# A change to a kernel

A Trainium2 kernel in raw Bass. Each change is traced through the code before it is run; then its result is given, and at the end why.

## The inputs

From the reference program:

~~~python
D_MODEL = 1024
BATCH = 1
SEQ = 512
DEPTH = 2
DEC_BATCH = 8
DEC_SEQ = 4
PAST_LEN = 2048
PAGE_SIZE = 128
SSM_GROUP = 16
N_GROUPS = D_MODEL // SSM_GROUP
SSM_STATE = 64
HEAD_DIM = 64
N_HEADS = D_MODEL // HEAD_DIM
N_KV_HEADS = 4
Q_PER_KV = N_HEADS // N_KV_HEADS
WINDOW = 128
NUM_BUCKETS = 32
MAX_DISTANCE = 128
D_FF = ((8 * D_MODEL // 3 + 127) // 128) * 128
CONV_WIDTH = 3
PLE_DIM = 256
N_A_LAYERS = DEPTH // 2
N_B_LAYERS = DEPTH - N_A_LAYERS
EPS = 1e-6
kernel_name = 'yoco_s5_swa_sink_convffn_step'
~~~

The reference program's inputs, by name, type and shape:

~~~text
x_prompt: float32 [1, 512, 1024]
x_sample: float32 [8, 4, 1024]
state_ssm_re: float32 [1, 8, 64, 64]
state_ssm_im: float32 [1, 8, 64, 64]
state_ffn_conv: float32 [2, 8, 2, 5632]
cache_k_win: float32 [8, 128, 4, 64]
cache_v_win: float32 [8, 128, 4, 64]
p_prompt: float32 [2, 1, 512, 256]
p_sample: float32 [2, 8, 4, 256]
g_mix: float32 [2, 1024]
g_ffn: float32 [2, 1024]
g_ple: float32 [2, 1024]
ssm_lam_re: float32 [1, 64, 64]
ssm_lam_im: float32 [1, 64, 64]
ssm_log_dt: float32 [1, 64]
ssm_b_re: float32 [1, 64, 64, 16]
ssm_b_im: float32 [1, 64, 64, 16]
ssm_c_re: float32 [1, 64, 16, 64]
ssm_c_im: float32 [1, 64, 16, 64]
ssm_d: float32 [1, 1024]
w_glu: float32 [1, 1024, 2048]
b_glu: float32 [1, 2048]
g_kv: float32 [1024]
w_k: float32 [1024, 256]
w_v: float32 [1024, 256]
k_norm: float32 [64]
w_q: float32 [1, 1024, 1024]
q_norm: float32 [1, 64]
sinks: float32 [1, 16]
w_o: float32 [1, 1024, 1024]
rel_bias: float32 [32, 16]
w_up: float32 [2, 1024, 5632]
conv_w: float32 [2, 3, 5632]
conv_b: float32 [2, 5632]
w_down: float32 [2, 2816, 1024]
w_ple_in: float32 [2, 256, 1024]
w_ple_gate: float32 [2, 1024, 1024]
~~~

## The kernel

This version passes the check below. Parts that the changes do not touch are left out, as marked.

~~~python
import math
from contextlib import ExitStack
import numpy as np
import concourse.bass as bass
from concourse import mybir
F32 = mybir.dt.float32
F32R = mybir.dt.float32r
I32 = mybir.dt.int32
ALU = mybir.AluOpType
ACT = mybir.ActivationFunctionType
AX_X = mybir.AxisListType.X
P = 128
D = 1024
KC = D // P
SEQ = 512
NSEQ = 8
STEPS = 4
NTOK = SEQ + NSEQ * STEPS
# ... lines 19 to 21 left out
CH = 8
NB = SEQ // CH
NU_ = NB + NSEQ
NC_ = NB + 2 * NSEQ
NBL = D // 16
PAIRS = 32
FQ = 4
CG = 16
FF = 2816
FC = FF // P
# ... lines 32 to 53 left out
V_GMIX, V_GFFN, V_GPLE, V_GKV, V_D, V_BGLU, V_KN, V_QN, V_N = 0, 16, 32, 48, 56, 64, 80, 81, 82
def constants():
# ... lines 56 to 75 left out
    for row in range(P):
        c[row, C_MSK + row % CG] = 1.0
# ... lines 78 to 80 left out
class Chain:
    def __init__(self, eng, sem):
        self.eng, self.sem, self.base, self.k, self.i, self.per = eng, sem, 0, 0, None, 0
# ... lines 84 to 86 left out
        at = self.base + self.k
# ... lines 88 to 91 left out
    def leave(self, turns):
        assert self.k == self.per, (self.k, self.per)
        self.base += turns * self.per
        self.k, self.i = 0, None
def build(nc, x_prompt, x_sample, state_ssm_re, state_ssm_im, state_ffn_conv, cache_k_win, cache_v_win,
# ... lines 97 to 101 left out
    with ExitStack() as ctx:
# ... lines 103 to 127 left out
        def sem(name):
            name, _ = shared(name)
            if name not in sems:
                sems[name] = ctx.enter_context(nc.semaphore(name))
            return sems[name]
# ... lines 133 to 136 left out
        ctx.enter_context(nc.sbuf_tensor("arena", [P, room // 4 - 8], F32))
        class Region:
            def __init__(self, at):
                self.at = at
            def __call__(self, name, shape, dt=F32):
                t = nc.alloc_sbuf_tensor_at(name, shape, dt, offset=self.at)
                self.at += (int(np.prod(shape[1:])) * 4 + 31) // 32 * 32
                assert self.at <= base + room - 32, (name, self.at - base - room)
# ... lines 145 to 153 left out
        spl_at = perm.at
        SPL = perm("SPL", [P, 2, 2, SLOT, P], F32R)
        wk_at = perm.at
# ... lines 157 to 161 left out
        VEC = perm("VEC", [P, V_N])
        CP = perm("CP", [P, 2, 4, FC * 2])
# ... lines 164 to 171 left out
        PC = nc.alloc_sbuf_tensor_at("PC", [P, PAIRS, 2, CH, CG], F32, offset=n_at)
        early = Region(n_at + 2 * PAIRS * CH * CG * 4)
        TAB = early("TAB", [P, 2, 1024])
        KKE = early("KKE", [P, KC // 2, 2 * CH - 1, CG])
        SSQ = early("SSQ", [P, CH])
        RST = early("RST", [P, CH])
        MSK = early("MSK", [P, CG])
        DG = early("DG", [P, KC, CG])
        DGV = early("DGV", [P, KC])
        assert early.at <= spl_at
# ... lines 182 to 188 stand in the diff
        assert scr.at <= wk_at
        DEC = nc.alloc_sbuf_tensor_at("DEC", [P, PAIRS, NB], F32, offset=wk_at)
        TV = nc.alloc_sbuf_tensor_at("TV", [P, 2, NSEQ, PAIRS], F32, offset=wk_at)
        Z = nc.alloc_sbuf_tensor_at("Z", [P, KC, 2, NTOK], F32R, offset=perm.at)
        XS = nc.alloc_sbuf_tensor_at("XS", [P, CH, D], F32, offset=perm.at)
        KT = [nc.alloc_sbuf_tensor_at("KT%d" % h, [P, KC // 2, 8, CH * CG], F32, offset=o) for h, o in
              ((0, perm.at + KC * NTOK * 4), (1, n_at))]
        BD = nc.alloc_sbuf_tensor_at("BD", [P, 2, PAIRS, 2 * CG], F32, offset=perm.at + KC * NTOK * 4 - 8192)
        BN = nc.alloc_sbuf_tensor_at("BN", [PAIRS, 2, P, CG], F32, offset=n_at)
        ph1 = Region(perm.at + 2 * KC * NTOK * 4)
        uz_at = ph1.at
        UZ = ph1("UZ", [P, NBL, NC_])
        ca_at = ph1.at
        CA = ph1("CA", [P, 2, PAIRS, CH + 1, CG])
        PR = ph1("PR", [P, PR_ROWS, PAIRS])
        h0_at = ph1.at
        H0 = ph1("H0", [P, 2, NSEQ, PAIRS])
        VSM = ph1("VSM", [P, 2, NSEQ, PAIRS])
        FS = ph1("FS", [P, 2, PAIRS])
# ... lines 208 to 213 stand in the diff
        VSO = nc.alloc_sbuf_tensor_at("VSO", [P, 2, 2, P], F32, offset=h0_at)
        stg = Region(uz_at)
        LAMS = stg("LAMS", [64, P])
        VECS = stg("VECS", [V_N, P])
        CPS = stg("CPS", [88, 4, P])
        STS = stg("STS", [P, 2, 2, P])
        LD2 = stg("LD2", [2, PAIRS])
        SEL = stg("SEL", [2, P])
        G2 = stg("G2", [2, PAIRS * CG])
        GS = stg("GS", [P, PAIRS * CG])
        SQJ = stg("SQJ", [P, D])
        assert stg.at <= uz_at + NBL * NC_ * 4
# ... lines 226 to 237 left out
        YS = yst("YS", [P, 4, D])
        YSS = yst("YSS", [32, D])
# ... lines 240 to 245 left out
        at = Region(perm.at)
# ... lines 247 to 267 left out
        PTR = ug("PTR", [P, 2, 2, 512])
        QC = ug("QC", [P, 2, P])
        QM = ug("QM", [P, 2, NSEQ, P])
        assert ug.at <= nl_at + KC * NTOK * 4
        PB0 = nc.alloc_sbuf_tensor_at("PB0", [P, 4, 256], F32, offset=perm.at + (2 * KC - 2) * NTOK * 4)
        ACC = ctx.enter_context(nc.psum_tensor("ACC", [P, 4, 512], F32))
        SS = ctx.enter_context(nc.psum_tensor("SS", [P, 2, 512], F32))
        MI = ctx.enter_context(nc.psum_tensor("MI", [P, 2, 512], F32))
        ZB = (MI[:], ACC[:, 2:4, :])
        ZH, ZL = Z[:, :, 0, :], Z[:, :, 1, :]
# ... lines 278 to 284 stand in the diff
            "(b c n) -> c b n", c=CG, n=TAPS) for h in range(2)]
        def by_chunk(row):
            return row.rearrange("p (h t) -> p h t", h=2)[:, :, 0:HP].rearrange("p h (c i) -> p h c i", i=CH)
        def by_sample(row):
            return row.rearrange("p (h t) -> p h t", h=2)[:, :, HP:HT].rearrange("p h (b t) -> p h b t", t=STEPS)
        def acc(u):
            return ACC[:, 2 * u:2 * u + 2, 0:HT]
        def halves(row):
            return row.rearrange("p (h t) -> p h t", h=2)
        UPB = ((ACC[:, 0:2, :], ACC[:, 2:4, :]), (SS[:, 0:2, :], MI[:, 0:2, :]))
# ... lines 295 to 307 left out
        def window(h0, h1, t0, rows, cols):
            at0 = 127 - t0
            v = flat[h0:h1, at0:at0 + rows * (BW - 1)].rearrange("h (t s) -> h t s", s=BW - 1)
            return v[:, :, 0:cols]
# ... lines 312 to 319 left out
        def head_rows(a):
            return slice(HD * a, HD * a + HD)
        def block_at(n):
            return HT * (n // 2) + P * (n % 2)
        def outputs_of(g, S2):
            if units[g] is None:
                return [((slice(4 * p2, 4 * p2 + 4), slice(HT * h + HP, HT * h + HT)),
# ... lines 327 to 329 left out
            return [((slice(4 * p2 + r0, 4 * p2 + r0 + 2), slice(block_at(n), block_at(n) + P)),
# ... lines 331 to 338 left out
        def _(sp):
            LOAD = [sem("load0"), sem("load1")]
            with nc.allow_non_contiguous_dma(reason="64 small elements"):
# ... lines 342 to 346 left out
                sp.dma_start(G2[:].rearrange("a (q c) -> a q c", c=CG),
                             g_mix[0].rearrange("(q a c) -> a q c", a=2, c=CG)).then_inc(sem("g_in"), 16)
            for r, src in enumerate((ssm_b_re, ssm_b_im)):
                sp.dma_start(BN[:, r], src[0].rearrange("(q a) s c -> q (a s) c", a=2)).then_inc(sem("b_in"), 16)
            sp.wait_ge(sem("x_pair2"), 16)
            for r, src in enumerate((ssm_c_re, ssm_c_im)):
                sp.dma_start(CN[:, r].rearrange("q a c s -> q (a c s)"),
                             src[0].rearrange("(q a) c s -> q (a c s)", a=2)).then_inc(sem("c_in"), 16)
            with nc.allow_non_contiguous_dma(reason="64 small elements"):
                sp.dma_start(MSK[:], consts[:, C_MSK:C_MSK + CG]).then_inc(sem("mask_in"), 16)
            for at0, src in ((V_GMIX, g_mix), (V_GFFN, g_ffn), (V_GPLE, g_ple)):
                sp.dma_start(VECS[at0:at0 + 16, :], src.rearrange("l (c p) -> (l c) p", p=P)).then_inc(sem("vec_in"), 16)
# ... lines 359 to 364 left out
            for r, src in enumerate((state_ssm_re, state_ssm_im)):
# ... lines 366 to 375 left out
            def stream(name, parts, begin=0):
# ... lines 377 to 384 left out
                if name == "glu":
                    for h in range(2):
                        sp.wait_ge(sem("kk_ready"), h + 1)
                        sp.dma_start(bias_rows.rearrange("h a n -> (h a n)")[P * TAPS * h:P * TAPS * (h + 1)].rearrange("(p n) -> p n", n=TAPS),
                                     KKE[:].rearrange("p f t c -> p (f t c)")).then_inc(sem("kk_out"), 16)
                        sp.wait_ge(sem("uz_made"), len(XG))
                        if h:
                            sp.wait_ge(sem("v_made"), KC // 2)
                        sp.wait_ge(sem("kk_out"), 16 * h + 16)
                        for f in range(KC // 2):
                            for j in range(CH):
                                at0 = ROW * f + CG * (CH - 1 - j)
# ... lines 397 to 402 stand in the diff
                else:
                    with sp.Fori(begin, n) as i:
                        turn(i, True)
            def up_parts(l):
                return lambda i, u: [(RAW[:, u, 0:KC, :], columns(w_up[l], i * P + FF * u))]
            def down_parts(l):
                return lambda i, u: [(RAW[:, u, 0:SLOT, :],
                                      w_down[l, SLOT * P * u:SLOT * P * (u + 1), :].rearrange("(k p) n -> p k n", p=P)[:, :, bass.ds(i * P, P)])]
            def ple_parts(l):
                return lambda i, u: [(RAW[:, u, 0:KC, :], columns(w_ple_gate[l], i * 2 * P + P * u)),
                                     (RAW[:, u, KC:KC + 2, :], columns(w_ple_in[l], i * 2 * P + P * u))]
            stream("glu", lambda i, u: [(RAW[:, u, 0:KC, :], columns(w_glu[0], (i + 1) * P + (D * (1 - u) - P)))])
# ... lines 415 to 452 left out
        def _(pool):
            chain = Chain(pool, sem("pool_chain"))
            LOAD = [sem("load0"), sem("load1")]
            PIN = nc.gpsimd
            PIN.memset(XS[64:NC_, 0:CH // 2, :], 0.0).then_inc(sem("xz_set"), 1)
# ... lines 458 to 466 left out
            PIN.memset(KKE[:, :, 0:CH - 1, :], 0.0).then_inc(sem("kz_set"), 1)
            pool.wait_ge(sem("kz_set"), 1)
            def powers(h):
                pairs = slice(PAIRS // 2 * h, PAIRS // 2 * h + PAIRS // 2)
                for at0, n, to, row in ((0, 1, 1, A_RE), (0, 2, 2, A2_RE), (0, 4, 4, A4_RE), (4, 1, 8, A4_RE)):
                    tab = [TAB[:, k, 0:PAIRS // 2 * n * CG].rearrange("p (q c) -> p q c", c=n * CG) for k in range(2)]
                    for o in range(2):
                        for k in range(2):
                            last = PIN.tensor_tensor(tab[k], CA[:, o ^ k, pairs, at0:at0 + n, :].rearrange("p q t c -> p q (t c)"),
                                                     PR[:, row + k, pairs].unsqueeze(2).to_broadcast([P, PAIRS // 2, n * CG]), ALU.mult)
# ... lines 477 to 486 stand in the diff
                w = A4_RE + 2 if lv == 0 else t - 3
                PIN.tensor_tensor(PR[:, X4:X4 + 2, :], PR[:, w:w + 2, :], PR[:, w:w + 2, :], ALU.mult)
                chain.link(PIN.tensor_tensor(PR[:, X6, :], PR[:, w, :], PR[:, w + 1, :], ALU.mult))
                PIN.tensor_tensor(PR[:, t, :], PR[:, X4, :], PR[:, X5, :], ALU.subtract)
                PIN.tensor_tensor(PR[:, t + 2, :], PR[:, X4, :], PR[:, X5, :], ALU.subtract)
                last = PIN.tensor_tensor(PR[:, t + 1, :], PR[:, X6, :], PR[:, X6, :], ALU.add)
                if lv < 5:
                    chain.link(last)
            last.then_inc(sem("turns_ready"), 1)
# ... lines 496 to 503 stand in the diff
            powers(1)
            pool.wait_ge(sem("h_ready"), KC)
            def split(name, i, u, kt, count):
                n = i * 2 + strip_of(name, u)
                hi, lo = SPL[:, u, 0, 0:kt, :], SPL[:, u, 1, 0:kt, :]
                pool.wait_ge(LOAD[u], (n - u) * 32 + 64)
                if count:
                    pool.wait_ge(sem("strip_done"), n - 1)
                PIN.tensor_tensor(TIC[:], EPSB[:], EPSB[:], ALU.add)
                PIN.tensor_scalar(hi, RAW[:, u, 0:kt, :], 1.0, 1.0, ALU.mult, ALU.mult).then_inc(sem("high_done"), 1)
                pool.wait_ge(sem("high_done"), n + 1)
                PIN.tensor_tensor(lo, RAW[:, u, 0:kt, :], hi.bitcast(F32), ALU.subtract).then_inc(sem("split_done"), 1)
            def sample_queries():
# ... lines 517 to 520 left out
                for p2 in range(2):
                    for h in range(2):
# ... lines 523 to 526 left out
                        for b in range(4):
                            at0 = (P + 16) * (4 * h + b)
                            last = PIN.tensor_scalar(flat_q[:, at0:at0 + 16].rearrange("p (r t) -> p r t", r=RQ), src[:, b],
                                                     1.0, 1.0, ALU.mult, ALU.mult)
                last.then_inc(sem("smp_placed"), 1)
            def scale(g):
# ... lines 533 to 538 left out
            for name, n in order:
# ... lines 540 to 543 left out
                if name == "wo":
                    split(name, 0, 0, kt, True)
                    for g in range(NU):
                        scale(g)
# ... lines 548 to 554 left out
        def _(pe):
# ... lines 556 to 566 left out
            for r in range(2):
                for c in range(CG):
                    last = tr(ACC[:, 2 + r, PAIRS * c:PAIRS * c + PAIRS], BN[:, r, :, c], IDN[0:PAIRS, 0:PAIRS])
            last.then_inc(sem("b_made"), 1)
            pe.wait_ge(sem("c_in"), 32)
            for r in range(2):
                for c in range(CG):
                    for a in range(2):
                        last = mm(ACC[64 * a:64 * a + 64, r, PAIRS * c:PAIRS * c + PAIRS], CN[:, r, a, c, :],
# ... lines 576 to 582 left out
            for m in range(KC):
                for jh in range(2):
# ... lines 585 to 588 left out
                    for j in range(4):
                        last = turn(XB[2 * (m % 2) + jh][:, NC_ * j:NC_ * j + NC_], XS[0:NC_, 4 * jh + j, P * m:P * m + P], NC_)
                    last.then_inc(sem("x_made"), 1)
            pe.wait_ge(sem("vec_in"), 160)
            pe.wait_ge(sem("x_turned"), 2 * KC)
            turn(ACC[:, 0, 0:V_N], VECS[:], V_N).then_inc(sem("vec_made"), 1)
            pe.wait_ge(sem("cp_in"), 128)
            for t in range(4):
                last = turn(ACC[:, 1, 88 * t:88 * t + 88], CPS[:, t, :], 88)
            last.then_inc(sem("cp_made"), 1)
            pe.wait_ge(sem("st_in"), 64)
            pe.wait_ge(sem("x_turned"), 2 * KC)
            for r in range(2):
                for h in range(2):
# ... lines 603 to 615 stand in the diff
                for h in range(2):
                    last = mm(SS[:, h, 0:HT], ONES[:], SQS[:, HT * h:HT * h + HT], start=True, stop=True)
                last.then_inc(sem(name + "_total"), 1)
            def turn_b(f):
                pe.wait_ge(sem("pc_ready"), f // 4 + 1)
                pe.wait_ge(sem("uz_done"), len(XG))
                for x in range(2):
                    if f:
                        pe.wait_ge(sem("bt_done"), 2 * f + x - 1)
                    for q in range(2):
                        for r in range(2):
                            at0 = P * (2 * q + r)
                            last = turn(MI[:, x, at0:at0 + P], PC[:, FQ * f + 2 * x + q, r].rearrange("p j c -> p (j c)"), P)
# ... lines 629 to 635 stand in the diff
                        for r in range(2):
                            pair = PAIRS // 2 * h + FQ * f + q
                            mm(out[32 * q:32 * q + 32, P * f:P * f + P], BD[:, r, pair, :],
                               CA[:, r, pair, 0:CH, :].rearrange("p t c -> p (t c)"), start=r == 0, stop=False,
                               skip_group_check=True)
                    last = mm(out[:, P * f:P * f + CG], IDN[:], DG[:, KC // 2 * h + f, :], start=False, stop=True,
                              skip_group_check=True)
                last.then_inc(sem("kk_made"), 1)
            def inputs(f):
                pe.wait_ge(sem("bt_done"), 2 * f + 2)
                if f:
                    pe.wait_ge(sem("v_taken"), f)
                    pe.wait_ge(sem("vsm_done"), f)
                else:
                    pe.wait_ge(sem("vec_done"), 2)
                for q in range(FQ):
                    for r in range(2):
                        for a in range(2):
                            rows = slice(64 * a, 64 * a + 64)
                            last = mm(ACC[rows, r, NU_ * q:NU_ * q + NU_],
                                      PC[:, FQ * f + q, r].rearrange("p j c -> p (j c)")[:, rows],
                                      UZ[:, 8 * f + 2 * q + a, NSEQ:NC_], start=True, stop=True, skip_group_check=True)
                last.then_inc(sem("v_made"), 1)
            def outputs(f):
                par = f % 2
                pe.wait_ge(sem("kt_in%d" % f), 16 * CH)
                if f:
                    pe.wait_ge(sem("y_taken"), f)
                else:
                    pe.wait_ge(sem("kk_taken"), 1)
                for q in range(FQ):
                    for a in range(2):
                        mm(SS[0:NU_, a, P * q:P * q + P], UZ[:, 8 * f + 2 * q + a, 0:NU_], KT[f // 4][:, f % 4, 2 * q + a, :],
# ... lines 669 to 674 stand in the diff
                            rows = slice(64 * a, 64 * a + 64)
                            last = mm(SS[0:NU_, a, P * q:P * q + P], HSV[rows, par, r, q, 0:NU_],
                                      CA[rows, r, FQ * f + q, 1:CH + 1, :].rearrange("p t c -> p (t c)"),
                                      start=False, stop=r == 1, skip_group_check=True)
                last.then_inc(sem("y_made"), 1)
            def turn_z(f):
                pe.wait_ge(sem("y_taken"), f + 1)
                if f >= 2:
                    pe.wait_ge(sem("z_split"), f - 1)
                if f == 1:
                    pe.wait_ge(sem("kk_taken"), 2)
                for i in range(CH):
                    last = turn(ZB[f % 2][:, i // 4, NU_ * (i % 4):NU_ * (i % 4) + NU_], ZTK[0:NU_, i, :], NU_)
                last.then_inc(sem("z_turned"), 1)
            turn_b(0)
            turn_b(1)
# ... lines 691 to 704 stand in the diff
                    if ready:
                        pe.wait_ge(sem(ready), k0 + k + 1 + before(ready))
                    for n, (w, x) in enumerate(((0, xh), (0, xl), (1, xh))):
                        for h in range(2):
                            last = mm(out[:, h, :], SPL[:, u, w, w0 + k, :], x[:, k0 + k, HT * h:HT * h + HT],
                                      start=start and k == 0 and n == 0, stop=stop and k == kt - 1 and n == 2)
                return last
            def strip(name, i, u, per=2):
                pe.wait_ge(sem("split_done"), i * per + (strip_of(name, u) + 1))
            def glu(i, between=(None, None)):
# ... lines 715 to 812 left out
            def ple(l):
# ... lines 814 to 828 left out
                def half_product(out, kt, w0, xh, xl, h):
                    for k in range(kt):
                        for n, (w, x) in enumerate(((0, xh), (0, xl), (1, xh))):
# ... lines 832 to 851 left out
                if l == 1:
# ... lines 853 to 863 left out
                    for m in range(KC - 1):
                        last = turn(ACC[0:32, m // 4, P * (m % 4):P * (m % 4) + P], HSMP[:, m, :], P)
# ... lines 866 to 875 left out
                    turn(ACC[0:32, m // 4, P * (m % 4):P * (m % 4) + P], HSMP[:, m, :], P).then_inc(sem("smp_turned"), 1)
# ... lines 877 to 933 left out
            S = ACC[:].rearrange("p (g a) (b n) -> p g (a b) n", g=2, b=2)
# ... lines 935 to 1043 left out
        def _(act):
            chain = Chain(act, sem("act_chain"))
            A = nc.scalar.activation
            def copy(out, in_, **kw):
                return A(out, in_, ACT.Copy, **kw)
# ... lines 1049 to 1056 left out
            def high_square(name, m, g0, dst, first=False):
# ... lines 1058 to 1060 left out
                gain = VEC[:, g0 + m:g0 + m + 1] if isinstance(m, int) else VEC[:, bass.ds(m + g0, 1)]
                A(dst[:, m, :], H[:, m, :], ACT.Copy, scale=gain).then_inc(sem(name + "_high"), 1)
                A(SQ, H[:, m, :], ACT.Square).then_inc(sem(name + "_sq"), 1)
            def root(name):
# ... lines 1065 to 1068 left out
                A(halves(RSTD[:]), SS[:, :, 0:HT], ACT.Sqrt, bias=EPSB[:], scale=1.0 / D).then_inc(sem(name + "_root"), 1)
            def high(name, of, g0, dst):
                with act.Fori(0, KC) as i:
                    act.wait_ge(sem(of + "_h"), i + 1 + before(of + "_h"))
                    A(dst[:, i, :], H[:, i, :], ACT.Copy, scale=VEC[:, bass.ds(i + g0, 1)]).then_inc(sem(name + "_high"), 1)
            chunks = x_prompt[0].rearrange("(c j) d -> c j d", j=CH)
            act.wait_ge(sem("lam_in"), 48)
            act.dma_start(XS[0:NSEQ, 0:STEPS, :], x_sample).then_inc(sem("x_in"), 16)
            act.dma_start(XS[NU_:NC_, STEPS:CH, :], x_sample).then_inc(sem("x_in"), 16)
            act.wait_ge(sem("xz_set"), 1)
            for i in range(4):
                act.dma_start(XS[NSEQ:NU_, 2 * i:2 * i + 2, :], chunks[:, 2 * i:2 * i + 2, :]).then_inc(sem("x_pair%d" % i), 16)
# ... lines 1081 to 1084 left out
            for j in range(CH):
# ... lines 1086 to 1089 left out
                junk = SQJ[0:NC_, :] if j % 2 else ZTK[0:NC_].rearrange("p i c -> p (i c)")
                A(junk, XS[0:NC_, j, :], ACT.Square, accum_out=SSQ[0:NC_, j:j + 1]).then_inc(sem("x_squared"), 1)
            act.wait_ge(sem("ones_set"), 1)
            act.wait_ge(sem("x_squared"), CH)
            A(RST[0:NC_, :], SSQ[0:NC_, :], ACT.Sqrt, bias=EPSB[0:NC_, :], scale=1.0 / D).then_inc(sem("rs_root"), 1)
            act.wait_ge(sem("c_made"), 1)
            for r in range(2):
                copy(CA[:, r, :, 0, :], ACC[:, r, :].rearrange("p (c q) -> p q c", q=PAIRS), scale=1.0 - 2.0 * r).then_inc(sem("c_turned"), 1)
            for m in range(KC):
                for jh in range(2):
                    act.wait_ge(sem("x_made"), 2 * m + jh + 1)
                    src = XB[2 * (m % 2) + jh][:, 0:4 * NC_].rearrange("p (j c) -> p j c", c=NC_)
                    if jh == 0:
                        copy(by_sample(H[:, m, :]), src[:, :, 0:NSEQ].rearrange("p t (h b) -> p h b t", h=2))
                    copy(by_chunk(H[:, m, :])[:, :, :, 4 * jh:4 * jh + 4],
                         src[:, :, NSEQ:NU_].rearrange("p j (h c) -> p h c j", h=2)).then_inc(sem("x_turned"), 1)
            act.wait_ge(sem("st_made"), 1)
            for r in range(2):
                copy(H0[:, r].rearrange("p b (h q) -> p h b q", h=2),
# ... lines 1109 to 1127 stand in the diff
                pairs = slice(PAIRS // 2 * h, PAIRS // 2 * h + PAIRS // 2)
                for a in range(2):
                    rows = slice(64 * a, 64 * a + 64)
                    last = copy(BD[rows, :, pairs, CG * a:CG * a + CG].rearrange("p r q c -> p q r c"), PC[rows, pairs, :, CH - 1, :])
                last.then_inc(sem("bd_ready"), 1)
                act.wait_ge(sem("bd_ready"), h + 1)
            def turned_b(f):
                for x in range(2):
                    act.wait_ge(sem("bt_made"), 2 * f + x + 1)
                    q0 = FQ * f + 2 * x
                    copy(PC[:, q0:q0 + 2].rearrange("p q r j c -> p (q r j c)"), MI[:, x, :]).then_inc(sem("bt_done"), 1)
            def kernels(h, src):
                act.wait_ge(sem("kk_made"), h + 1)
                if h:
                    act.wait_ge(sem("kk_out"), 16)
                act.wait_ge(sem("kz_set"), 1)
                copy(KKE[:, :, CH - 1:, :], src.rearrange("p (f t c) -> p f t c", f=KC // 2, c=CG)).then_inc(sem("kk_taken"), 1)
                act.wait_ge(sem("kk_taken"), h + 1)
                nc.scalar.activation(TIC2[:], EPSB[:], ACT.Copy).then_inc(sem("kk_ready"), 1)
            def mirror(k):
                act.wait_ge(sem("rot_made"), k + 1)
                c0 = NB // 2
                lo, hi = ((1, c0 // 2), (c0 // 2, c0))[k]
                for r in range(2):
                    last = copy(EROT[:, r, :, c0 - hi + 1:c0 - lo + 1], EROT[:, r, :, c0 + hi - 1:c0 + lo - 1:-1], scale=1.0 - 2.0 * r)
                    if k == 0:
                        copy(EROT[:, r, :, 0:1], PR[:, TURNS + 15 + r, :].unsqueeze(2), scale=1.0 - 2.0 * r)
                last.then_inc(sem("rot_done"), 1)
            def samples(f):
                act.wait_ge(sem("v_made"), f + 1)
                for r in range(2):
                    last = copy(VSM[:, r, :, FQ * f:FQ * f + FQ].rearrange("p b q -> p q b"),
                                ACC[:, r, 0:NU_ * FQ].rearrange("p (q c) -> p q c", c=NU_)[:, :, NB:NU_])
                last.then_inc(sem("vsm_done"), 1)
                if f >= 2:
                    act.wait_ge(sem("y_made"), f - 1)
                for r in range(2):
                    last = copy(HSV[:, f % 2, r, :, 0:NSEQ], H0[:, r, :, FQ * f:FQ * f + FQ].rearrange("p b q -> p q b"))
                last.then_inc(sem("h0_placed"), 1)
# ... lines 1167 to 1175 left out
            def gelu(f):
                act.wait_ge(sem("y_made"), f + 1)
                copy(FS[:, :, FQ * f:FQ * f + FQ], HSV[:, f % 2, :, :, NU_])
                if f:
                    act.wait_ge(sem("z_turned"), f)
                out = ZTK[0:NU_].rearrange("p i (q a c) -> p a q i c", a=2, c=CG)
                for a in range(2):
                    last = A(out[:, a], SS[0:NU_, a, :].rearrange("p (q i c) -> p q i c", q=FQ, i=CH), ACT.Gelu_apprx_tanh)
                last.then_inc(sem("y_taken"), 1)
            blocks_b(0)
            turned_b(0)
# ... lines 1187 to 1209 stand in the diff
            def load_ffn(l):
                c = sem("cst_in%d" % l)
                act.dma_start(CST[:], state_ffn_conv[l].rearrange("b k n -> (b k) n")).then_inc(c, 16)
                act.dma_start(PST[:, 0:4, :], p_prompt[l, 0].rearrange("(b p) d -> p b d", p=P)).then_inc(c, 16)
                act.dma_start(PST[0:32, 4, :], p_sample[l].rearrange("b t d -> (b t) d")).then_inc(c, 16)
            nc.scalar.activation(TIC2[:], EPSB[:], ACT.Sigmoid)
            def gate(i):
                act.wait_ge(sem("strip_done"), i * 2 + 1)
                act.wait_ge(sem("glu_taken1"), i)
                A(halves(SG), acc(0), ACT.Sigmoid, bias=VEC[:, bass.ds(i + (V_BGLU + KC), 1)]).then_inc(sem("glu_taken0"), 1)
            act.wait_ge(sem("strip_done"), 1)
            act.wait_ge(sem("z_split"), KC)
            A(halves(SG), acc(0), ACT.Sigmoid, bias=VEC[:, V_BGLU + KC:V_BGLU + KC + 1]).then_inc(sem("glu_taken0"), 1)
            high_square("n1", 0, V_GFFN, NH, True)
            act.wait_ge(sem("fs_out"), 1)
            for r, (dp, ds_) in enumerate(((ssm_re_p, ssm_re_s), (ssm_im_p, ssm_im_s))):
# ... lines 1226 to 1254 left out
            def up(l):
# ... lines 1256 to 1260 left out
                def taps(i, s_, u):
# ... lines 1262 to 1264 left out
                    copy(up_conv(s_, u), E[:, 2:2 + CONV], scale=CP[:, l, 3, bass.ds(ch, 1)]).then_inc(sem(name + "_newest"), 1)
                    copy(CT[:, ch, :].rearrange("p (j s) -> p j s", s=2),
                         E[:, TAIL0:TAIL0 + 54].rearrange("p (j s) -> p j s", s=6)[:, :, 0:2]).then_inc(sem(name + "_tail"), 1)
                def body(i, s_, end=False):
                    taps(i, s_, 0)
                    act.wait_ge(sem(name + "_cg"), i + 1 + before(name + "_cg"))
                    A(WK[:, 2, 0:CONV], up_conv(s_, 0), ACT.Silu, bias=CP[:, l, 0, bass.ds(i, 1)]).then_inc(sem(name + "_silu"), 1)
# ... lines 1272 to 1285 left out
            def down(l):
# ... lines 1287 to 1298 left out
                def high_square(m):
                    act.wait_ge(sem(norm + "_h"), m + 1 + before(norm + "_h"))
                    act.wait_ge(sem(norm + "_summed"), m + before(norm + "_summed"))
                    gain = VEC[:, g0 + m:g0 + m + 1] if isinstance(m, int) else VEC[:, bass.ds(m + g0, 1)]
                    A(NH[:, m, :], H[:, m, :], ACT.Copy, scale=gain).then_inc(sem(norm + "_high"), 1)
# ... lines 1304 to 1316 left out
            def ple(l):
# ... lines 1318 to 1325 left out
                def take_result(m, u):
                    act.wait_ge(sem("y_turned"), m + 1)
                    cols = slice(P * m, P * m + P) if isinstance(m, int) else bass.ds(m * P, P)
                    copy(YS[:, :, cols], SS[:, u, :].rearrange("p (b n) -> p b n", b=4)).then_inc(sem("y_done"), 1)
                def send(i):
                    act.wait_ge(sem("y_done"), i * 2 + 2)
                    cols = slice(2 * P * i, 2 * P * i + 2 * P) if isinstance(i, int) else bass.ds(i * 2 * P, 2 * P)
                    act.dma_start(y_prompt[0].rearrange("(b p) n -> p b n", p=P)[:, :, cols], YS[:, :, cols]).then_inc(sem("y_out"), 16)
# ... lines 1334 to 1367 left out
                else:
                    act.wait_ge(sem("smp_turned"), 1 + before("smp_turned"))
                    copy(YSS[:, 0:512], ACC[0:32, 0, :]).then_inc(sem("smp_out"), 1)
                    act.wait_ge(sem("y_done"), KC - 1)
                    for h in range(2):
                        act.wait_ge(sem("half_turned"), h + 1 + before("half_turned"))
                        copy(YS[:, 2 * h:2 * h + 2, D - P:D], SS[:, 1 - h, 0:2 * P].rearrange("p (b n) -> p b n", b=2)).then_inc(sem("half_out"), 1)
                        act.wait_ge(sem("half_out"), h + 1 + before("half_out"))
                        act.dma_start(y_prompt[0].rearrange("(b p) n -> p b n", p=P)[:, 2 * h:2 * h + 2, D - 2 * P:D],
                                      YS[:, 2 * h:2 * h + 2, D - 2 * P:D]).then_inc(sem("y_out"), 16)
# ... lines 1378 to 1399 left out
            def head_root(n):
# ... lines 1401 to 1403 left out
                A(halves(SG), SS[:, :, 0:HT], ACT.Sqrt, bias=EPSB[:], scale=1.0 / HD).then_inc(sem("head_root"), 1)
# ... lines 1405 to 1467 left out
            copy(YSS[:, 512:D], ACC[0:32, 1, :]).then_inc(sem("smp_out"), 1)
# ... lines 1469 to 1473 left out
        def _(dve):
# ... lines 1475 to 1478 left out
            cp = nc.vector.tensor_copy
# ... lines 1480 to 1485 left out
            nc.vector.memset(XS[0:NSEQ, CH // 2:CH, :], 0.0).then_inc(sem("xs_zero"), 1)
            dve.wait_ge(sem("lam_turned"), 1)
            cp(PR[:, LR:LR + 2, :].rearrange("p a q -> p (a q)"), SS[:, 0, 0:64])
            cp(pr(X0), SS[:, 0, 64:96]).then_inc(sem("lam_taken"), 1)
            dve.wait_ge(sem("lam_taken"), 1)
            INV = (720.0, 120.0, 24.0, 6.0, 2.0, 1.0)
            def step(n, out, x):
# ... lines 1493 to 1508 left out
                if n == 13:
                    return cp(pr(KI).bitcast(I32), pr(X1))
# ... lines 1511 to 1567 left out
            def squares(at0):
                T(PR[:, X4:X4 + 4, :], PR[:, at0:at0 + 4, :], PR[:, at0:at0 + 4, :], M_)
                return T(PR[:, Y0:Y0 + 2, :], PR[:, at0:at0 + 4:2, :], PR[:, at0 + 1:at0 + 4:2, :], M_)
            def sums(to):
                T(PR[:, to:to + 4:2, :], PR[:, X4:X4 + 4:2, :], PR[:, X4 + 1:X4 + 4:2, :], S_)
                return T(PR[:, to + 1:to + 4:2, :], PR[:, Y0:Y0 + 2, :], PR[:, Y0:Y0 + 2, :], A_)
# ... lines 1574 to 1593 left out
            cp(PA[:, 0:2, :], PR[:, F_RE:F_RE + 2, :])
            cp(PA[:, 2:8, :].rearrange("p (k x) q -> p k x q", x=2),
# ... lines 1596 to 1599 left out
            for r in range(2):
                last = T(BC[:, r], ACC[:, 2 + r, :].rearrange("p (c q) -> p q c", q=PAIRS), GS[:].rearrange("p (q c) -> p q c", c=CG), M_)
# ... lines 1602 to 1613 left out
            def steps(pairs, j0, n):
                return [PC[:, pairs, r, j0:j0 + n, :].rearrange("p q j c -> p q (j c)") for r in range(2)]
            both = slice(0, PAIRS)
            link(times_power(0, both, [BC[:, r] for r in range(2)], steps(both, 7, 1), CG))
            for h in range(2):
                pairs = slice(PAIRS // 2 * h, PAIRS // 2 * h + PAIRS // 2)
                link(times_power(2, pairs, steps(pairs, 7, 1), steps(pairs, 6, 1), CG))
                link(times_power(4, pairs, steps(pairs, 6, 2), steps(pairs, 4, 2), 2 * CG))
                if h == 0:
                    dve.wait_ge(sem("rs_root"), 1)
# ... lines 1624 to 1634 stand in the diff
            for lv in range(5):
                m = 2 ** lv
                c0 = NB // 2
                nq = min(PAIRS, 512 // m)
                eb = [x[:, 0:2 * nq * m].rearrange("p (o q c) -> p o q c", o=2, q=nq) for x in (TE[:], EA)]
                for g in range(PAIRS // nq):
                    pairs = slice(nq * g, nq * g + nq)
                    for r in range(2):
                        by = PR[:, TURNS + 3 * lv + r:TURNS + 3 * lv + r + 2, pairs].unsqueeze(3).to_broadcast([P, 2, nq, m])
                        last = T(eb[r], EROT[:, r, pairs, c0:c0 + m].unsqueeze(1).to_broadcast([P, 2, nq, m]), by, M_)
                    link(last)
                    T(EROT[:, 0, pairs, c0 + m:c0 + 2 * m], eb[0][:, 0], eb[1][:, 0], S_)
                    last = T(EROT[:, 1, pairs, c0 + m:c0 + 2 * m], eb[0][:, 1], eb[1][:, 1], A_)
                    if lv == 3:
                        last.then_inc(sem("rot_made"), 1)
                        dve.wait_ge(sem("rot_made"), 1)
# ... lines 1651 to 1656 stand in the diff
            dve.wait_ge(sem("dec_set"), 1)
            def scan(f):
                par = f % 2
                e = [EROT[:, j, FQ * f:FQ * f + FQ, :].unsqueeze(1).to_broadcast([P, 2, FQ, NB]) for j in range(2)]
                dve.wait_ge(sem("v_made"), f + 1)
                dve.wait_ge(sem("vsm_done"), f + 1)
                if f == 0:
                    dve.wait_ge(sem("rot_done"), 2)
                src = ACC[:, 0:2, 0:NU_ * FQ].rearrange("p r (q c) -> p r q c", c=NU_)[:, :, :, 0:NB]
                for j, dst in enumerate((T1, T2)):
# ... lines 1667 to 1713 left out
            def glu(i):
                dve.wait_ge(sem("strip_done"), i * 2 + 2)
                dve.wait_ge(sem("glu_taken0"), i + 1)
                bias = VEC[:, V_BGLU + i:V_BGLU + i + 1] if isinstance(i, int) else VEC[:, bass.ds(i + V_BGLU, 1)]
# ... lines 1718 to 1739 left out
            def low(name, m, g0, hi, lo):
                dve.wait_ge(sem(name + "_high"), m + 1 + before(name + "_high"))
                gain = VEC[:, g0 + m:g0 + m + 1] if isinstance(m, int) else VEC[:, bass.ds(m + g0, 1)]
# ... lines 1743 to 1751 left out
            def up(l):
# ... lines 1753 to 1759 left out
                def conv(i, s_, u):
# ... lines 1761 to 1768 left out
                    STT(C, E[:, 1:1 + CONV], CP[:, l, 2, bass.ds(ch, 1)], C, M_, A_).then_inc(sem(name + "_tap"), 1)
                    dve.wait_ge(sem(name + "_tap"), i * 2 + u + 1 + before(name + "_tap"))
                    STT(C, E[:, 0:CONV], CP[:, l, 1, bass.ds(ch, 1)], C, M_, A_).then_inc(sem(name + ("_cg", "_cv")[u]), 1)
                def body(i, s_):
# ... lines 1773 to 1776 left out
                    S, C, out, bias = WK[:, 2, :], up_conv(s_, 1), up_acc(s_, 0), CP[:, l, 0, bass.ds(i + FC, 1)]
# ... lines 1778 to 1807 left out
            def ple(l):
# ... lines 1809 to 1839 left out
                else:
                    m = KC - 1
                    for h in range(2):
                        half = slice(HT * h, HT * h + HT)
# ... lines 1844 to 1858 left out
            link(TS(VEC[:, V_QN:V_QN + 1], VEC[:, V_QN:V_QN + 1], HD ** -0.5, None, M_))
            def head(n):
# ... lines 1861 to 1863 left out
                STT(row, row, VEC[:, g:g + 1], SG, M_, M_).then_inc(sem("head_done"), 1)
            def sample_bias():
                dve.wait_ge(sem("sbt_in"), 16 * NSEQ * KVH)
                dve.wait_ge(sem("snk_in"), 32)
                link(cp(SBI[:, :, 0:P], SBT[:, :, 0:P]))
# ... lines 1869 to 1899 left out
            S = ACC[:].rearrange("p (g a) (b n) -> p g (a b) n", g=2, b=2)
            def slots(x):
                return x.rearrange("p (a j) -> p a j", a=2)
            def maxima(g):
# ... lines 1904 to 1908 left out
                for j in range(4):
# ... lines 1910 to 1914 left out
                    nc.vector.tensor_tensor_reduce(out=probs(g)[:, j, w0:w], in0=S[:, g % 2, j, w0:w], in1=bias, scale=1.0,
# ... lines 1916 to 1929 left out
            def rest(g):
                dve.wait_ge(sem("att_out"), g + 1)
                for where, src in outputs_of(g, SS):
                    last = cp(output_view(g, XQH, where), src)
# ... lines 1934 to 1958 left out
_OUTS = [(1, SEQ, D), (NSEQ, STEPS, D), (1, 1, 64, 64), (1, 1, 64, 64), (1, NSEQ, 64, 64), (1, NSEQ, 64, 64),
         (2, 1, 2, 2 * FF), (2, NSEQ, 2, 2 * FF), (1, WIN, KVH, HD), (1, WIN, KVH, HD), (NSEQ, WIN, KVH, HD),
         (NSEQ, WIN, KVH, HD)]
def kernel(**inputs):
# ... lines 1963 to 1966 left out
    for name in _INS + ['consts']:
        a = constants() if name == 'consts' else np.ascontiguousarray(inputs[name])
# ... lines 1969 to 1971 left out
    for i, shape in enumerate(_OUTS):
# ... lines 1973 to 1976 left out
~~~

## The check

Each version is built for the chip and then run in the instruction-level simulator with its race detector on. The run must end, and the outputs must be finite and agree with the reference within bounds. A version can fail by a data race, a semaphore race, a deadlock, NaN or inf, wrong values, a read of memory that it has not written, or a refusal by the build. The simulator fills memory that was never written with NaN and refuses most reads of bytes that still belong to an earlier tile.

## Change 1, to the kernel above

~~~diff
--- before.py
+++ after.py
@@ -182,7 +182,6 @@
         scr = Region(spl_at)
         EROT = scr("EROT", [P, 2, PAIRS, NB])
         V = scr("V", [P, 2, FQ, NB])
-        XN = nc.alloc_sbuf_tensor_at("XN", [P, NBL // 2, CH, CG], F32, offset=spl_at)
         T1 = scr("T1", [P, 2, FQ, NB])
         T2 = scr("T2", [P, 2, FQ, NB])
         TE = nc.alloc_sbuf_tensor_at("TE", [P, 1024], F32, offset=spl_at + (2 * PAIRS * NB + 2 * FQ * NB) * 4)
@@ -208,6 +207,8 @@
         hsv_at = ph1.at
         HSV = ph1("HSV", [P, 2, 2, FQ, NU_ + 1])
         ZTK = ph1("ZTK", [P, CH, P])
+        XN = [nc.alloc_sbuf_tensor_at("XN%d" % k, [P, NBL // 4, CH, CG], F32, offset=o) for k, o in enumerate((wk_at, hsv_at))]
+        assert ph1.at - hsv_at >= NBL // 4 * CH * CG * 4
         CN = nc.alloc_sbuf_tensor_at("CN", [PAIRS, 2, 2, CG, 64], F32, offset=ca_at)
         BC = nc.alloc_sbuf_tensor_at("BC", [P, 2, PAIRS, CG], F32, offset=hsv_at)
         FSO = nc.alloc_sbuf_tensor_at("FSO", [PAIRS, 2, P], F32, offset=h0_at + 2 * NSEQ * PAIRS * 4)
@@ -278,7 +279,7 @@
         PA = SS[:, 0, 256:512].rearrange("p (j q) -> p j q", q=PAIRS)
         EA = ACC[:, 2:4, :].rearrange("p b n -> p (b n)")
         XB = (MI[:, 0], MI[:, 1], ACC[:, 0], ACC[:, 1])
-        XG = [(h, NBL // 2 * h + b, min(6, NBL // 2 - b)) for h in range(2) for b in range(0, NBL // 2, 6)]
+        XG = [(k, b, min(6, NBL // 4 - b)) for k in range(4) for b in range(0, NBL // 4, 6)]
         ROW = (2 * CH - 1) * CG
         TAPS = ROW * (KC // 2)
         kernel_rows = [bias_rows.rearrange("h a n -> (h a n)")[P * TAPS * h:P * TAPS * (h + 1)].rearrange(
@@ -397,6 +398,7 @@
                                 sp.dma_start(KT[h][CG * j:CG * j + CG, f],
                                              kernel_rows[h][:, :, at0:at0 + CG * CH]).then_inc(sem("kt_in%d" % (KC // 2 * h + f)), 16)
                     sp.wait_ge(sem("kt_in%d" % (KC - 1)), 16 * CH)
+                    sp.wait_ge(sem("ca_ready"), 4)
                     turn(0, False)
                     with sp.Fori(1, n) as i:
                         turn(i, True)
@@ -477,10 +479,11 @@
                         chain.link(last)
                         last = PIN.tensor_tensor(CA[:, o, pairs, to:to + n, :].rearrange("p q t c -> p q (t c)"),
                                                  tab[0], tab[1], (ALU.add, ALU.subtract)[o])
-                        if not (o == 1 and to == 8):
+                        if o == 1 and to >= 4:
+                            last.then_inc(sem("ca_ready"), 1)
+                            pool.wait_ge(sem("ca_ready"), 2 * h + to // 4)
+                        else:
                             chain.link(last)
-                last.then_inc(sem("ca_ready"), 1)
-                pool.wait_ge(sem("ca_ready"), h + 1)
             pool.wait_ge(sem("powers_in"), 1)
             for lv in range(6):
                 t = TURNS + 3 * lv
@@ -496,8 +499,7 @@
             pool.wait_ge(sem("turns_ready"), 1)
             pool.wait_ge(sem("c_turned"), 2)
             powers(0)
-            pool.wait_ge(sem("x_scaled"), 2 * CH)
-            pool.wait_ge(sem("x_made"), 2 * KC)
+            pool.wait_ge(sem("uz_made"), len(XG))
             PIN.memset(BD[:], 0.0).then_inc(sem("bd_zero"), 1)
             chain.link(PIN.tensor_scalar(DEC[:], PR[:, R8, :].unsqueeze(2).to_broadcast([P, PAIRS, NB]), 1.0, 1.0, ALU.mult, ALU.mult))
             PIN.memset(DEC[:, :, 0:1], 0.0).then_inc(sem("dec_set"), 1)
@@ -603,13 +605,13 @@
                     last = turn(MI[:, r, P * h:P * h + P], STS[:, r, h, :], P)
             last.then_inc(sem("st_made"), 1)
             pe.wait_ge(sem("h0_done"), 2)
-            for g, (h, b0, n) in enumerate(XG):
-                pe.wait_ge(sem("x_scaled"), CH * (h + 1))
+            for g, (k, b0, n) in enumerate(XG):
+                pe.wait_ge(sem("x_scaled"), CH * (k + 1))
                 if g >= 2:
                     pe.wait_ge(sem("uz_done"), g - 1)
                 for b in range(n):
                     last = turn(MI[:, g % 2, NC_ * b:NC_ * b + NC_],
-                                XN[0:NC_, b0 - NBL // 2 * h + b].rearrange("p j c -> p (j c)"), NC_)
+                                XN[k % 2][0:NC_, b0 + b].rearrange("p j c -> p (j c)"), NC_)
                 last.then_inc(sem("uz_made"), 1)
             def total(name):
                 pe.wait_ge(sem(name + "_summed"), KC + before(name + "_summed"))
@@ -629,7 +631,7 @@
                     last.then_inc(sem("bt_made"), 1)
             def kernels(h, out):
                 pe.wait_ge(sem("bd_ready"), h + 1)
-                pe.wait_ge(sem("ca_ready"), h + 1)
+                pe.wait_ge(sem("ca_ready"), 2 * h + 1)
                 pe.wait_ge(sem("dg_ready"), 1)
                 for f in range(KC // 2):
                     for q in range(FQ):
@@ -669,6 +671,8 @@
                            start=q == 0, stop=False, skip_group_check=True)
                 pe.wait_ge(sem("h0_placed"), f + 1)
                 pe.wait_ge(sem("h_ready"), f + 1)
+                if f % (KC // 2) == 0:
+                    pe.wait_ge(sem("ca_ready"), 4 * f // KC + 2)
                 for q in range(FQ):
                     for r in range(2):
                         for a in range(2):
@@ -691,14 +695,16 @@
             kernels(0, SS[:, 1, :])
             inputs(0)
             for f in range(2, KC):
+                if f == KC - 2:
+                    inputs(1)
                 turn_b(f)
             for f in range(KC):
-                if f + 1 < KC:
+                if 1 < f + 1 < KC:
                     inputs(f + 1)
+                if f == 2:
+                    kernels(1, ACC[:, 2, :])
                 if f:
                     turn_z(f - 1)
-                if f == 1:
-                    kernels(1, ACC[:, 2, :])
                 outputs(f)
             def product(u, out, kt, k0, xh, xl, start, stop, w0=0, ready=None):
                 for k in range(kt):
@@ -1109,19 +1115,19 @@
                      MI[:, r, 0:256].rearrange("p (h b q) -> p h b q", h=2, b=NSEQ)).then_inc(sem("h0_done"), 1)
             act.wait_ge(sem("rs_ready"), 1)
             act.wait_ge(sem("x_made"), 2 * KC)
-            for g, (h, b0, n) in enumerate(XG):
-                if b0 == NBL // 2 * h:
-                    if g:
-                        act.wait_ge(sem("uz_made"), g)
-                    for j in range(CH):
-                        copy(XN[0:NC_, :, j, :], XS[0:NC_, j, D // 2 * h:D // 2 * h + D // 2].rearrange("p (b c) -> p b c", c=CG),
-                             scale=RST[0:NC_, j:j + 1]).then_inc(sem("x_scaled"), 1)
+            def scale_rows(k):
+                cols = slice(D // 4 * k, D // 4 * k + D // 4)
+                for j in range(CH):
+                    copy(XN[k % 2][0:NC_, :, j, :], XS[0:NC_, j, cols].rearrange("p (b c) -> p b c", c=CG),
+                         scale=RST[0:NC_, j:j + 1]).then_inc(sem("x_scaled"), 1)
+            scale_rows(0)
+            scale_rows(1)
+            for g, (k, b0, n) in enumerate(XG):
                 act.wait_ge(sem("uz_made"), g + 1)
-                copy(UZ[:, b0:b0 + n, :].rearrange("p b c -> p (b c)"), MI[:, g % 2, 0:NC_ * n]).then_inc(sem("uz_done"), 1)
-            act.wait_ge(sem("vec_made"), 1)
-            copy(VEC[:], ACC[:, 0, 0:V_N]).then_inc(sem("vec_done"), 1)
-            act.wait_ge(sem("cp_made"), 1)
-            copy(CP[:].rearrange("p l v c -> p (l v c)"), ACC[:, 1, 0:352]).then_inc(sem("vec_done"), 1)
+                at0 = NBL // 4 * k + b0
+                copy(UZ[:, at0:at0 + n, :].rearrange("p b c -> p (b c)"), MI[:, g % 2, 0:NC_ * n]).then_inc(sem("uz_done"), 1)
+                if k < 2 and b0 + n == NBL // 4:
+                    scale_rows(k + 2)
             def blocks_b(h):
                 act.wait_ge(sem("bd_zero"), 1)
                 act.wait_ge(sem("pc_ready"), h + 1)
@@ -1187,23 +1193,25 @@
             turned_b(1)
             kernels(0, SS[:, 1, :])
             samples(0)
+            mirror(0)
+            mirror(1)
             for f in range(2, KC // 2):
                 turned_b(f)
             blocks_b(1)
             for f in range(KC // 2, KC):
                 if f == KC - 2:
-                    mirror(0)
-                    mirror(1)
+                    samples(1)
                 turned_b(f)
             for f in range(KC):
-                if f + 1 < KC:
+                if 1 < f + 1 < KC:
                     samples(f + 1)
+                if f == 2:
+                    kernels(1, ACC[:, 2, :])
                 if f:
                     high_z(f - 1)
-                if f == 1:
-                    kernels(1, ACC[:, 2, :])
                 gelu(f)
             high_z(KC - 1)
+            act.wait_ge(sem("vec_done"), 2)
             act.wait_ge(sem("fs_turned"), 1)
             copy(FSO[:].rearrange("q r n -> q (r n)"), MI[0:PAIRS, 1, 0:256])
             copy(VSO[:].rearrange("p r h n -> p (r h n)"), MI[:, 0, :]).then_inc(sem("fs_out"), 1)
@@ -1624,11 +1632,14 @@
                     nc.vector.reciprocal(RST[0:NC_, :], RST[0:NC_, :]).then_inc(sem("rs_ready"), 1)
                 times_power(6, pairs, steps(pairs, 4, 4), steps(pairs, 0, 4), 4 * CG).then_inc(sem("pc_ready"), 1)
                 dve.wait_ge(sem("pc_ready"), h + 1)
-            dve.wait_ge(sem("vec_done"), 1)
+            dve.wait_ge(sem("vec_made"), 1)
+            cp(VEC[:], ACC[:, 0, 0:V_N]).then_inc(sem("vec_done"), 1)
+            dve.wait_ge(sem("cp_made"), 1)
+            cp(CP[:].rearrange("p l v c -> p (l v c)"), ACC[:, 1, 0:352]).then_inc(sem("vec_done"), 1)
+            dve.wait_ge(sem("vec_done"), 2)
             link(T(DGV[:], VEC[:, V_D:V_D + KC], VEC[:, V_GMIX:V_GMIX + KC], M_))
             dve.wait_ge(sem("mask_in"), 16)
             T(DG[:], MSK[:].unsqueeze(1).to_broadcast([P, KC, CG]), DGV[:].unsqueeze(2).to_broadcast([P, KC, CG]), M_).then_inc(sem("dg_ready"), 1)
-            dve.wait_ge(sem("uz_made"), len(XG))
             dve.wait_ge(sem("turns_ready"), 1)
             nc.vector.memset(EROT[:, 0, :, NB // 2:NB // 2 + 1], 1.0)
             link(nc.vector.memset(EROT[:, 1, :, NB // 2:NB // 2 + 1], 0.0))
@@ -1651,6 +1662,7 @@
                     elif lv < 3:
                         link(last)
             last.then_inc(sem("rot_made"), 1)
+            dve.wait_ge(sem("uz_made"), len(XG))
             for par in range(2):
                 last = nc.vector.memset(HSV[:, par, :, :, NSEQ:NSEQ + 1], 0.0)
             link(last)
~~~

### Trace

1. The hunks in order.
   - The single 16 KiB XN at `spl_at` goes.
   - XN0 at `wk_at` and XN1 at `hsv_at` come in, with an assert.
   - XG becomes quarters.
   - SP gains a wait on ca_ready 4.
   - `powers` increments ca_ready at to=4 and to=8.
   - Pool's BD and DEC work waits on uz_made.
   - The PE transposes read `XN[k % 2]`.
   - PE `kernels` waits 2h+1, and `outputs` waits on ca_ready when f is 0 or 4.
   - PE moves inputs(1) before turn_b(6) and kernels(1) to f=2.
   - ACT gets `scale_rows` and loses the VEC and CP copies.
   - ACT moves its mirrors, samples(1) and kernels(1), and gains a vec_done wait.
   - DVE takes over the VEC and CP copies, and its uz_made wait moves below the EROT build.

2. Sizes. XN0 and XN1 are each 16·8·16·4 = 8192 bytes per partition. HSV is 2·2·4·73·4 = 4672 bytes and ZTK is 4096, so `ph1.at - hsv_at` is 8768 and the assert holds. DEC is 32·64·4 = 8192 bytes at the same `wk_at`, so XN0 covers exactly DEC's range. XG gives b = 0, 6, 12 with n = 6, 6, 4 for four k, which is 12 groups. Six turns need 480 fp32 of a 512-column bank. The copy shapes are [80,16,16] on both sides.

3. Can scaling overwrite XN before PE has read it? ACT runs scale_rows(0) and scale_rows(1), so x_scaled reaches 16. Groups 0 to 2 need 8 and groups 3 to 5 need 16. At g=2, `b0 + n == NBL // 4` holds after ACT waited for uz_made 3, so the reads of XN0 are done and scale_rows(2) may write it. At g=5 the same happens for XN1 with uz_made 6. Groups 6 to 8 need x_scaled 24, supplied after g=2; groups 9 to 11 need 32, supplied after g=5. PE's `uz_done, g - 1` guards the two MI banks. At g=6 it needs uz_done 5, which ACT has given before scale_rows(3). There is no cycle and no overwrite.

4. XN1 lies on BC, HSV and ZTK. BC is read by DVE in `times_power(0, both, ...)`, whose last operation is linked before the reciprocal that raises rs_ready. ACT waits for rs_ready before scaling. ZTK also served as the junk of the squares, and ACT waited `x_squared, CH`. On the far side, the DVE memset of HSV now follows `dve.wait_ge(sem("uz_made"), len(XG))`. ACT's samples(0) writes HSV after v_made 1, which PE raises after all its transposes; the Trainium skill's PSUM page states that matmuls start and complete in program order. These waits cover every printed neighbour.

5. XN0 lies on DEC. Pool writes DEC after uz_made 12. BD overlaps XS (bytes 9216 to 17408 of a 32768-byte tensor), and the old waits on x_scaled and x_made were removed. uz_made 12 implies that PE passed x_scaled 32, hence all reads of XS by the scaling; PE's x_made turns precede on its own queue. The replacement wait is as strong as the removed pair.

6. EROT is no longer on XN, so is its early build safe? It also writes EA = ACC banks 2 and 3. Those banks held b_made, read by DVE itself for BC. XB, vec, cp and inputs use MI and ACC banks 0 and 1, and kernels(0) uses SS bank 1. TE lies past EROT and V. Nothing printed conflicts.

7. VEC and CP on DVE: vec_made and cp_made are awaited, ACC banks 0 and 1 are read, and DVE then waits for its own vec_done 2 before DGV. PE writes bank 1 while DVE may read bank 0; the banks differ. PE's inputs(0) keeps `vec_done, 2` before writing ACC 0 and 1. ACT's first printed VEC reader is the gate, after its new wait. The staging VECS and CPS are overwritten by UZ only after uz_made 1, which follows the vec and cp turns on PE.

8. ca_ready counts. For h=0, to=4 gives 1 and to=8 gives 2; for h=1 they give 3 and 4. The o=0 results are still linked. The step (4,1,8) reads CA index 4 after the wait on 2h+1. `kernels` reads indices 0 to 7, complete at 1 or 3. `outputs` reads 1 to 8: f=0 waits 2, f=4 waits 16//8+2 = 4. Pool may be writing index 8 during kernels(1), which is disjoint. The last TAB reads are no longer implied by kk_made 2, and SP's `ca_ready, 4` restores that before the weight loads. Pool reaches 4 without any weight load, so this cannot cycle.

9. Does the new order deadlock? PE: turn_b(0), turn_b(1), kernels(0), inputs(0), turn_b(2..5), inputs(1), turn_b(6), turn_b(7). ACT: blocks_b(0), turned_b(0), turned_b(1), kernels(0), samples(0), mirrors, turned_b(2), turned_b(3), blocks_b(1), turned_b(4), turned_b(5), samples(1), turned_b(6), turned_b(7). The mirrors wait on rot_made 2, which DVE reaches from turns_ready, mask_in and vec_made without needing turn_b. inputs(1) needs v_taken 1 from scan(0), whose printed waits are v_made 1, vsm_done 1 and rot_done 2, all earlier; bt_done 4 is earlier too. samples(1) then meets v_made 2. The rest of scan is left out.

10. The final loop. f=0 runs outputs(0) only, since `1 < f + 1` excludes it. f=1 runs inputs(2) (vsm_done 2 already given), turn_z(0), outputs(1). f=2 runs inputs(3), kernels(1), turn_z(1), outputs(2). turn_z(1) writes ACC 2 and 3 and waits kk_taken 2; ACT at f=2 runs samples(3), kernels(1), high_z(1), in matching order. EA is finished by then, because outputs(0) needed h_ready 1 after scan(0). kernels(1) reads BD (bytes 9216 on), which Z reuses from m=2 (8704 on); turn_z(2) comes later on PE. KT[1] needs v_made 4 and kk_ready 2, both at f=2, before outputs(4). turn_z(0) into MI follows y_taken 1, which ACT gives after all of its turned_b copies. Nothing waits backwards.

11. Weighing. The riskiest new access is XN1 over BC and HSV. It is closed before by rs_ready behind the linked BC reads and after by DVE's moved uz_made wait. The next riskiest, the weakened ca_ready meaning, is closed by SP's wait on 4 and the waits in `outputs`. Remaining doubt sits in lines left out (RAW's place, the rest of scan). No fault was found, so a pass is expected.

Verdict before the run: it passes the check (chance of passing: 86 in 100).

### Result

The version passed the check. It also gave the right result on a Trainium2 chip.

## Why change 1 passed

A near version failed with a data race:

~~~text
RaceCondition: Single-core race (core 0)
WRITE(RAW_52) without proper synchronization with prior op READ(TAB_65) which is Pool instruction #95, but this WRITE is only synchronized with Pool instructions through #89. The current op is SDMA packets on HWDGE queue of SP (qSPDynamicHW) engines 0,1,2,3,4,5,6,7,8,9,10,11,12,13,14,15 (#99 on engine 0).
Prior Instruction I-752 :  PL TensorTensor wait:S[pool_chain]>=46 out=[dt.float32@CA_86_set+7040:[[9216, 128], [144, 16], [1, 16]]] in=[dt.float32@TAB_65_set:[[2048, 128], [1, 256]], dt.float32@TAB_65_set+1024:[[2048, 128], [1, 256]]] op=AluOpType.subtract  update:S[ca_ready]++1
[cut]
~~~

From that version to this one:

~~~diff
--- before.py
+++ after.py
@@ -399,4 +399,5 @@
                                              kernel_rows[h][:, :, at0:at0 + CG * CH]).then_inc(sem("kt_in%d" % (KC // 2 * h + f)), 16)
                     sp.wait_ge(sem("kt_in%d" % (KC - 1)), 16 * CH)
+                    sp.wait_ge(sem("ca_ready"), 4)
                     turn(0, False)
                     with sp.Fori(1, n) as i:
~~~

The place easiest to break is the weakened meaning of `ca_ready`. It is now raised twice per `powers` call, at `to` 4 and 8, and PE's `kernels(1)` waits only `2 * h + 1` = 3. The chain `kk_made`, `kk_taken`, `kk_ready`, `kt_in7` that SP follows before `turn(0, False)` therefore proves only Pool's `to` = 4 step. The `to` = 8 step still uses TAB: for each `o` two instructions write it and one reads it, six in all.

The message shows this gap. SP's write of RAW_52 is synchronized with Pool through #89, while #95, reading TAB_65, is unordered; 89 + 6 = 95. I-752 is the last of them: a subtract, so `o` is 1, writing CA at element 7040 = 4608 + 16·144 + 8·16, which is index 8 of the second half, and updating `ca_ready`.

The only differing line is `sp.wait_ge(sem("ca_ready"), 4)`, and it waits for exactly that increment. The wait of 4 in `outputs(4)` does not help SP, which waits for nothing from it before the load. In the kernel before the change, `ca_ready` rose once per call, after `to` = 8, and `kernels(1)` waited 2, so `kk_made` covered TAB. The deciding rule comes from the code's semaphore counts and the message's overlap.

The trace in hindsight. The forecast was right. Step 8 decided it: it saw that "The last TAB reads are no longer implied by kk_made 2", that SP's wait on 4 restores the order, and that Pool reaches 4 before any weight load. Step 11 ranked XN1 over BC and HSV above this place; the near version shows that `ca_ready` was the one that broke without its line. RAW's allocation is left out, so step 8's link from TAB to the weight loads rested on an unseen place; the message settles it by naming RAW_52 against TAB_65. The left-out part of `scan`, which step 9 named, is settled only as far as the whole version passes.

To carry over. When a semaphore is raised earlier so that a consumer can start sooner, list every other engine that relied on its old meaning through a chain of waits, above all a DMA that reuses scratch the producer still reads, and check that each waits for the final count, directly or through a chain of waits.
